# Re-spacing the projection fill schedule for the last two dilated head pairs in layer 0 attention

A Trainium2 kernel in raw Bass, reviewed for correctness before it was run.

## The reference

~~~python
import math
import jax, jax.numpy as jnp
from jax import lax
import numpy as np
D_MODEL = 1024
BATCH = 1
SEQ = 1024
DEPTH = 2
N_MEM = 256
HEAD_DIM = 64
N_DIL_HEADS = 12
DIL_WIDTH = N_DIL_HEADS * HEAD_DIM
DIL_PATTERNS = ((128, 1), (512, 4), (2048, 16))
BLOCK = 128
N_SGU_GROUPS = 12
SGU_GROUP_DIM = 64
SGU_WIDTH = N_SGU_GROUPS * SGU_GROUP_DIM
CHUNK = 128
N_MEM_HEADS = 4
MEM_WIDTH = N_MEM_HEADS * HEAD_DIM
MIX_WIDTH = DIL_WIDTH + MEM_WIDTH
D_FF = ((-(-8 * D_MODEL // 3) + 255) // 256) * 256
DN_ALPHA = (2 * DEPTH) ** 0.25
DN_BETA = (8 * DEPTH) ** -0.25
N_A = (DEPTH + 1) // 2
N_B = DEPTH // 2
IN_A = 3 * DIL_WIDTH + MEM_WIDTH
IN_B = 2 * SGU_WIDTH + MEM_WIDTH
LN_EPS = 1e-5
kernel_name = "hybrid_dilated_gmlp_memory_deepnorm"
def layer_norm(x, g, b):
    xf = x.astype(jnp.float32)
    mu = xf.mean(-1, keepdims=True)
    var = jnp.square(xf - mu).mean(-1, keepdims=True)
    y = (xf - mu) * lax.rsqrt(var + LN_EPS)
    return (y * g.astype(jnp.float32) + b.astype(jnp.float32)).astype(x.dtype)
def alibi_slopes(n):
    return jnp.exp2(-8.0 * (jnp.arange(n, dtype=jnp.float32) + 1.0) / n)
def band_pattern(q, k, v, slopes, window, dil):
    B, S, H, Dh = q.shape
    steps_max = window // dil
    L = S // dil
    n_blk = -(-L // BLOCK)
    Lp = n_blk * BLOCK
    def sub(t):
        return t.reshape(B, L, dil, H, Dh)
    qs = jnp.pad(sub(q), ((0, 0), (0, Lp - L), (0, 0), (0, 0), (0, 0)))
    qs = qs.reshape(B, n_blk, BLOCK, dil, H, Dh)
    def banded_keys(t):
        tp = jnp.pad(sub(t), ((0, 0), (BLOCK, Lp - L), (0, 0), (0, 0), (0, 0)))
        prev = tp[:, :Lp].reshape(B, n_blk, BLOCK, dil, H, Dh)
        cur = tp[:, BLOCK:].reshape(B, n_blk, BLOCK, dil, H, Dh)
        return jnp.concatenate([prev, cur], axis=2)
    kb = banded_keys(k)
    vb = banded_keys(v)
    s = jnp.einsum('bnqrhd,bnkrhd->bnrhqk', qs, kb).astype(jnp.float32) * (Dh ** -0.5)
    qi = jnp.arange(BLOCK)[:, None]
    ki = jnp.arange(2 * BLOCK)[None, :]
    steps = qi + BLOCK - ki
    key_idx = (jnp.arange(n_blk) * BLOCK)[:, None, None] - BLOCK + ki[None]
    valid = (steps >= 0) & (steps <= steps_max) & (key_idx >= 0)
    bias = -slopes[:, None, None] * (steps * dil).astype(jnp.float32)[None]
    s = s + bias[None, None, None]
    s = jnp.where(valid[None, :, None, None], s, -jnp.inf)
    m = s.max(-1, keepdims=True)
    p = jnp.exp(s - m)
    den = p.sum(-1)
    lse = m[..., 0] + jnp.log(den)
    o = jnp.einsum('bnrhqk,bnkrhd->bnqrhd', p.astype(v.dtype), vb)
    o = o / jnp.moveaxis(den, -1, 2)[..., None].astype(o.dtype)
    o = o.reshape(B, Lp, dil, H, Dh)[:, :L].reshape(B, S, H, Dh)
    lse = jnp.moveaxis(lse, -1, 2).reshape(B, Lp, dil, H)[:, :L].reshape(B, S, H)
    return o, lse
def dilated_attention(q, k, v):
    slopes = alibi_slopes(q.shape[2])
    outs, lses = [], []
    for window, dil in DIL_PATTERNS:
        o, lse = band_pattern(q, k, v, slopes, window, dil)
        outs.append(o)
        lses.append(lse)
    w = jax.nn.softmax(jnp.stack(lses, 0), axis=0).astype(q.dtype)
    return jnp.einsum('pbsh,pbshd->bshd', w, jnp.stack(outs, 0))
def causal_chunk_sgu(u, v, ln_g, ln_b, w_s, b_s):
    B, S, _ = v.shape
    v = layer_norm(v, ln_g, ln_b)
    vc = v.reshape(B, S // CHUNK, CHUNK, N_SGU_GROUPS, SGU_GROUP_DIM)
    ws = w_s * jnp.tril(jnp.ones((CHUNK, CHUNK), w_s.dtype))
    mixed = jnp.einsum('gts,bnsgc->bntgc', ws, vc) + b_s.T[None, None, :, :, None]
    return u * mixed.reshape(B, S, SGU_WIDTH)
def memory_attention(qm, mk, mv):
    s = jnp.einsum('bshd,bmhd->bhsm', qm, mk).astype(jnp.float32) * (HEAD_DIM ** -0.5)
    p = jax.nn.softmax(s, axis=-1).astype(mv.dtype)
    return jnp.einsum('bhsm,bmhd->bshd', p, mv)
def setup_inputs(seed: int = 0) -> dict:
    key = jax.random.key(seed)
    ks = jax.random.split(key, 18)
    f32 = jnp.float32
    D = D_MODEL
    def nrm(k, shape, scale):
        return jax.random.normal(k, shape, f32) * scale
    return {
        "x": nrm(ks[0], (BATCH, SEQ, D), 1.0),
        "mem": nrm(ks[1], (BATCH, N_MEM, D), 1.0),
        "a_w_in": nrm(ks[2], (N_A, D, IN_A), D ** -0.5),
        "b_w_in": nrm(ks[3], (N_B, D, IN_B), D ** -0.5),
        "sgu_ln_g": 1.0 + nrm(ks[4], (N_B, SGU_WIDTH), 0.02),
        "sgu_ln_b": nrm(ks[5], (N_B, SGU_WIDTH), 0.02),
        "sgu_w_s": nrm(ks[6], (N_B, N_SGU_GROUPS, CHUNK, CHUNK), CHUNK ** -0.5),
        "sgu_b_s": 1.0 + nrm(ks[7], (N_B, N_SGU_GROUPS, CHUNK), 0.02),
        "w_mem_kv": nrm(ks[8], (DEPTH, D, 2 * MEM_WIDTH), D ** -0.5),
        "w_out": nrm(ks[9], (DEPTH, MIX_WIDTH, D), DN_BETA * MIX_WIDTH ** -0.5),
        "ln_mix_g": 1.0 + nrm(ks[10], (DEPTH, D), 0.02),
        "ln_mix_b": nrm(ks[11], (DEPTH, D), 0.02),
        "w_gate": nrm(ks[12], (DEPTH, D, D_FF), D ** -0.5),
        "w_up": nrm(ks[13], (DEPTH, D, D_FF), D ** -0.5),
        "w_down": nrm(ks[14], (DEPTH, D_FF, D), DN_BETA * D_FF ** -0.5),
        "ln_ffn_g": 1.0 + nrm(ks[15], (DEPTH, D), 0.02),
        "ln_ffn_b": nrm(ks[16], (DEPTH, D), 0.02),
    }
def reference(x, mem, a_w_in, b_w_in, sgu_ln_g, sgu_ln_b, sgu_w_s, sgu_b_s, w_mem_kv, w_out,
              ln_mix_g, ln_mix_b, w_gate, w_up, w_down, ln_ffn_g, ln_ffn_b):
    B, S, _ = x.shape
    for i in range(DEPTH):
        j = i // 2
        mk, mv = jnp.split(mem @ w_mem_kv[i], 2, axis=-1)
        mk = mk.reshape(B, N_MEM, N_MEM_HEADS, HEAD_DIM)
        mv = mv.reshape(B, N_MEM, N_MEM_HEADS, HEAD_DIM)
        if i % 2 == 0:
            h = x @ a_w_in[j]
            q, k, v, qm = jnp.split(h, [DIL_WIDTH, 2 * DIL_WIDTH, 3 * DIL_WIDTH], axis=-1)
            hs = (B, S, N_DIL_HEADS, HEAD_DIM)
            mix = dilated_attention(q.reshape(hs), k.reshape(hs), v.reshape(hs)).reshape(B, S, DIL_WIDTH)
        else:
            h = x @ b_w_in[j]
            u, v, qm = jnp.split(h, [SGU_WIDTH, 2 * SGU_WIDTH], axis=-1)
            mix = causal_chunk_sgu(jax.nn.gelu(u), jax.nn.gelu(v), sgu_ln_g[j], sgu_ln_b[j],
                                   sgu_w_s[j], sgu_b_s[j])
        mo = memory_attention(qm.reshape(B, S, N_MEM_HEADS, HEAD_DIM), mk, mv).reshape(B, S, MEM_WIDTH)
        y = jnp.concatenate([mix, mo], axis=-1) @ w_out[i]
        x = layer_norm(DN_ALPHA * x + y, ln_mix_g[i], ln_mix_b[i])
        f = (jax.nn.silu(x @ w_gate[i]) * (x @ w_up[i])) @ w_down[i]
        x = layer_norm(DN_ALPHA * x + f, ln_ffn_g[i], ln_ffn_b[i])
    return x
_drawn_inputs = setup_inputs
def setup_inputs(seed=0):
    import zlib
    import numpy as np
    out = dict(_drawn_inputs(seed))
    spreads = {}
    factors = {}
    for name, (base, spread) in spreads.items():
        noise = np.random.default_rng([zlib.crc32(name.encode()), seed]).standard_normal(out[name].shape)
        drawn = base * np.exp(spread * noise) if base else spread * noise
        out[name] = __import__('jax').numpy.asarray(drawn.astype(out[name].dtype))
    for name, factor in factors.items():
        out[name] = (out[name] * factor).astype(out[name].dtype)
    return out
~~~

## The kernel before

This version passed the check below.

Parts that the change does not touch are left out, as marked.

~~~python
import numpy as np
import concourse.bass as bass
import concourse.mybir as mybir
F32 = mybir.dt.float32
F32R = mybir.dt.float32r
ALU = mybir.AluOpType
ACT = mybir.ActivationFunctionType
P = 128
S = 1024
D = 1024
M = 256
HD = 64
NT = S // P
KT = D // P
DIL_W = 768
MEM_W = 256
NDP = DIL_W // P
NMP = MEM_W // P
FF = 2816
NG = DIL_W // HD
NCH = FF // (2 * P)
ALPHA = float((2 * 2) ** 0.25)
EPS = 1e-5
PATTERNS = ((128, 1), (512, 4), (2048, 16))
UNIT = 1024
WS = 6
RS = 2
QSCALE = HD ** -0.5
U_MEM = (0, 98)
U_DIL = 6
U_V, U_U = 104, 110
U_OUT = (24, 116)
U_FFN = (32, 124)
U_END = 190
KB = 1024
A_XTH, A_XTL, A_XR = 0, 32 * KB, 64 * KB
A_WH, A_WL, A_RAW = 96 * KB, 120 * KB, 144 * KB
A_MV, A_MO, A_X = 152 * KB, 176 * KB, 184 * KB
A_SMALL = 206 * KB
# ... lines 40 to 47 left out
def build(nc, a, out):
# ... lines 49 to 52 left out
    def sem(name):
        if name not in sems:
            sems[name] = nc.alloc_semaphore(name)
# ... lines 56 to 58 left out
    XR = at("XR", [P, NT, D], F32, A_XR)
# ... lines 60 to 66 left out
    RB = at("RB", [P, 2, 2, HD], F32, A_WL + 19 * KB + 512)
# ... lines 68 to 72 left out
    MO = at("MO", [P, NMP, S], F32, A_MO)
# ... lines 74 to 99 left out
    B = at("B", [P, 2, S], F32, A_X + 12 * KB)
# ... lines 101 to 105 left out
    hidl = at("hidl", [P, 2, S], F32R, A_MV + 8 * KB)
    silu = at("silu", [P, 2, 512], F32, A_MO)
    hid = at("hid", [P, 2, 512], F32, A_MO + 4 * KB)
    V = at("V", [P, NT, DIL_W], F32, A_MV)
    WSh = at("WSh", [P, NG, P], F32R, A_X)
    WSl = at("WSl", [P, NG, P], F32R, A_X + 6 * KB)
    wsraw = at("wsraw", [P, NG, P], F32, A_X + 12 * KB)
    sgb = at("sgb", [P, 2, DIL_W], F32, A_X + 12 * KB)
    VSh = at("VSh", [P, 2, NT, HD], F32R, A_X + 12 * KB)
    VSl = at("VSl", [P, 2, NT, HD], F32R, A_X + 16 * KB)
    ub = at("ub", [P, 2, M], F32, A_X + 20 * KB)
    small_at = [A_SMALL]
    def small(name, shape):
        n = 4 * int(np.prod(shape[1:]))
        t = at(name, shape, F32, small_at[0])
        small_at[0] += -(-n // 32) * 32
        return t
    ident = small("ident", [P, P])
    mneg = small("mneg", [P, 16])
    den = small("den", [P, 16])
    st = small("st", [P, NT, 3, 6])
    mv = small("mv", [P, NT, 2])
    rstd = small("rstd", [P, NT])
    nmr = small("nmr", [P, NT])
    bst = small("bst", [P, NG])
    gcol = small("gcol", [P, 2, KT])
    eps = small("eps", [P, 1])
    zcol = small("zcol", [P, 1])
    rden = small("rden", [P, 4])
    tick = small("tick", [P, 16])
    ps = nc.alloc_psum_tensor("ps", [P, 8 * 512], F32)
    def bank(b, n=512, off=0):
        return ps[:, 512 * b + off:512 * b + off + n]
    def cols(w, c0):
        return w[:, bass.ds(c0, P)].rearrange("(k p) c -> p k c", p=P)
    def load(sp, u, src):
        if not (isinstance(u, int) and u < RS):
            sp.wait_ge(split_done, u - RS + 1)
        slot = load.turn % RS
        load.turn += 1
        dst = raw[:, slot, :]
        if len(src.shape) == 3:
            dst = dst.rearrange("p (k c) -> p k c", c=P)
        sp.dma_start(dst, src).then_inc(raw_landed[slot], 16)
    load.turn = 0
    split_done = sem("split_done")
    raw_landed = [sem(f"raw_landed{i}") for i in range(RS)]
    def used(u, c=None):
        for L in range(2):
            v = u - U_MEM[L]
            if 0 <= v < 3 * NMP:
                return projected(v // 3 + 8 * L, "qkv"[v % 3])
            v = u - U_OUT[L]
            if 0 <= v < KT:
                return go[L]("product", 16 * (v // 2 + 1))
            v = u - U_FFN[L]
            if 0 <= v < 6 * NCH:
                c, j = (v // 6, v % 6) if c is None else (c, v)
                if j < 4:
                    return gf[L]("up", 4 * c + 3 + j // 2)
                return gf[L]("product", 16 * (c + 1))
        v = u - U_DIL
        if 0 <= v < 3 * NDP:
            return projected(v // 3 + NMP, "qkv"[v % 3])
        if u < U_U:
            return sem("vproj_product"), NT * ((u - U_V) // 2 + 1)
        return sem("uproj_product"), NT * ((u - U_U) // 2 + 1)
    def slot_of(u):
        if u < U_OUT[0]:
            return u % 3
        if u < U_MEM[1]:
            return u % WS
        return [2, 3, 4, 0, 1, 2][u - U_MEM[1]] if u < U_V else (u - U_V) % WS
    def user_before(u):
        return max((v for v in range(u) if slot_of(v) == slot_of(u)), default=None)
    def split(pool, u, before=None, turn=None, rounds=None, slot=None):
        if slot is None:
            slot = slot_of(u)
            before = user_before(u) if before is None else before
        turn = u % RS if turn is None else turn
        pool.wait_ge(raw_landed[turn], 16 * (u // RS + 1) if rounds is None else 16 * rounds)
        if before is not None:
            pool.wait_ge(*(before if isinstance(before, tuple) else used(before)))
        nc.gpsimd.tensor_tensor(Wh[:, slot, :], raw[:, turn, :], zcol[:, 0:1].to_broadcast([P, UNIT]),
                                ALU.add).then_inc(high_done, 1)
        pool.wait_ge(high_done, u + 1)
        nc.gpsimd.tensor_tensor(Wl[:, slot, :], raw[:, turn, :], Wh[:, slot, :].bitcast(F32),
                                ALU.subtract).then_inc(split_done, 1)
    high_done = sem("high_done")
    def three(dst, wh, wl, xh, xl, first, last):
        nc.tensor.matmul(dst, wh, xh, start=first, stop=False)
        nc.tensor.matmul(dst, wh, xl, start=False, stop=False)
        return nc.tensor.matmul(dst, wl, xh, start=False, stop=last)
    def wtile(slot, k):
        return Wh[:, slot, k * P:(k + 1) * P], Wl[:, slot, k * P:(k + 1) * P]
    def rows_in(dst, slot, xh, xl, lo, n):
        for k in range(KT):
            wh, wl = wtile(slot, k)
            mm = three(dst, wh, wl, xh[:, k, lo:lo + n], xl[:, k, lo:lo + n], k == 0, k == KT - 1)
        return mm
    PAIRS = [("mem", 0), ("mem", 1)] + [("dil", p) for p in range(NDP)] + [("mem", 2), ("mem", 3)]
    STREAMS = (range(0, 8), range(8, 10))
    SU = 2
    RECIP_AT = 3
    def kind_of(g):
        return PAIRS[g][0]
    def layer_of(g):
        return 0 if g < 8 else 1
    def buf(g):
        return Buf0 if g < 8 else Buf1
    def tile_of(n):
        return 2 * (n // 4) + n % 2, (n // 2) % 2
    def width(kind, n):
        return M if kind == "mem" else P * (tile_of(n)[0] + 1)
    def items(kind):
        found = []
        for s in range(8):
            nk = 2 if kind == "mem" else 2 * (s // 2) + 2
            for lo in range(0, nk, 2):
                found.append((s, lo, lo == 0, lo + 2 >= nk))
        return found
    def item_of(kind, s):
        return max(i for i, it in enumerate(items(kind)) if it[0] == s)
    def blocks(kind, it):
        s, lo, _, last = it
        every = [(k, ab) for k in range(2) for ab in range(2)]
        return [x for x in every if not (kind == "dil" and last and x == (1, 0))]
    def n_units(kind, n):
        return 1 if kind == "mem" or n < 8 else 2
    def nh(kind):
        return 1 if kind == "mem" else 2
    ITEMS = [sum(len(items(kind_of(x))) for x in range(g)) for g in range(len(PAIRS) + 1)]
    UNITS = [sum(n_units(kind_of(x), n) for x in range(g) for n in range(16)) for g in range(len(PAIRS) + 1)]
    KV = [sum(nh(kind_of(x)) for x in range(g)) for g in range(len(PAIRS) + 1)]
    def unit(g, n, h):
        return UNITS[g] + sum(n_units(kind_of(g), m) for m in range(n)) + h
    def tile_before(g, n, h):
        owners = [16 * x + m for x in range(g + 1) for m in range(16) for _ in range(n_units(kind_of(x), m))]
        return owners[unit(g, n, h) - SU]
    def unit_cols(g, n, h):
        w = width(kind_of(g), n)
        return (w if w <= 512 else 512) if h == 0 else w - 512
    def probs_of(g, n, c0, c1):
        G = 16 * g + n
        if kind_of(g) == "mem":
            return Pm[G % 6 // 3][:, G % 3 * M + c0:G % 3 * M + c1]
        return Pd[G % 4][:, c0:c1]
    def probs_free(g, n):
        if kind_of(g) == "mem":
            before = 16 * g + n - 6
            if before < (0 if g < 8 else 128):
                return None
        elif g == NMP and n < 4:
            return at_("turned", ITEMS[g]) if n == 3 else None
        else:
            before = 16 * g + n - 4
        g1, n1 = before // 16, before % 16
        return at_("turned", ITEMS[g1] + item_of(kind_of(g1), n1 // 2) + 1)
    def at_(name, value=None):
        s = sem(f"att_{name}")
        return s if value is None else (s, value)
    def own(hd):
        return slice(HD * hd, HD * hd + HD)
    def other(hd):
        return own(1 - hd)
    def weight_unit(g, what):
        kind, p = PAIRS[g]
        return (U_MEM[layer_of(g)] + 3 * (p % NMP) if kind == "mem" else U_DIL + 3 * p) + "qkv".index(what)
    def rank(g, what, h):
        return 2 * g + h if what == "q" else KV[g] + h
    def projected(g, what):
        return at_(f"{what}_proj", 2 * g + 2 if what == "q" else KV[g + 1])
    GROUPS = [(what, g, h) for g in range(len(PAIRS)) for h in range(2) for what in "qkv"
              if what == "q" or h < nh(kind_of(g))]
    def evacuated(what, g, h):
        r = rank(g, what, h) + 1
        return at_("v_low", r) if what == "v" else at_(f"{what}_low", 2 * r)
    def proj_bank(g, what, h):
        return 6 if (what, g) in (("v", 0), ("v", 8)) else 2 + GROUPS.index((what, g, h)) % 2
    def proj_cols(g, what):
        return M if what != "q" and kind_of(g) == "mem" else 512
    def v_slot(g, t):
        if g >= 8:
            return 2 * (g % 2) + t
        return 4 * (g % 2) + t if t < 4 else 4 + t
    def spread(what, g, h, first, parts):
        ends = [sum(parts[:n]) for n in range(len(parts) + 1)]
        return {first + n: (what, g, h, ends[n], ends[n + 1]) for n in range(len(parts))}
    def plan(g, i):
        if g == 0:
            fills = [spread("q", 0, 1, 0, (4, 4)), spread("q", 1, 0, 3, (4, 4)), spread("k", 1, 0, 5, (8,)),
                     spread("v", 1, 0, 6, (8,)), spread("turn", 1, 0, 7, (8,)), spread("q", 1, 1, 7, (8,))]
        elif g == 1:
            fills = [spread("q", 2, 0, 1, (4, 4)), spread("k", 2, 0, 3, (4, 4)), spread("v", 2, 0, 5, (4, 4)),
                     spread("turn", 2, 0, 7, (8,)), spread("q", 2, 1, 7, (8,))]
        elif g == 8:
            fills = [spread("q", 8, 1, 0, (4, 4)), spread("q", 9, 0, 2, (4, 4)), spread("k", 9, 0, 4, (8,)),
                     spread("v", 9, 0, 5, (8,)), spread("turn", 9, 0, 6, (8,)), spread("q", 9, 1, 6, (4, 4))]
        elif g == 9:
            fills = []
        else:
            if g == 2:
                fills = [spread("k", g, 1, 0, (4, 4)), spread("v", g, 1, 2, (4, 4)), spread("turn", g, 1, 5, (8,))]
            else:
                fills = [spread("v", g, 1, 0, (4, 4)), spread("turn", g, 1, 3, (8,))]
            if g < 7:
                fills += [spread("q", g + 1, 0, 4, (3, 3, 2)) if g == 2 else spread("q", g + 1, 0, 2, (3, 3, 2)),
                          spread("k", g + 1, 0, 7, (3, 3, 2)) if g == 2 else spread("k", g + 1, 0, 5, (3, 3, 2)),
                          spread("v", g + 1, 0, 10, (3, 3, 2)) if g == 2 else spread("v", g + 1, 0, 8, (2, 2, 2, 2)),
                          spread("turn", g + 1, 0, 13, (8,)),
                          spread("q", g + 1, 1, 13, (4, 4)) if g == 2 else spread("q", g + 1, 1, 12, (3, 3, 2)),
                          spread("k", g + 1, 1, 15, (2, 2, 2, 2))]
        return [f[i] for f in fills if i in f]
    def stream(L):
        return [(g, i) for g in STREAMS[L] for i in range(len(items(kind_of(g))))]
    def closing(L, j):
        seq = stream(L)
        if 0 <= j < len(seq):
            g, i = seq[j]
            s, last = items(kind_of(g))[i][0], items(kind_of(g))[i][3]
            if last and s % 2 == 1:
                return g, s // 2
        return None
    LEAD = {"mem": 2, "dil": 1}
    def leads(L):
        steps = [(g, x) for g in STREAMS[L] for x in range(8)]
        seq = stream(L)
        made = 1
        soon, early, late = ([[] for _ in seq] for _ in range(3))
        for q, (g, x) in enumerate(steps):
            its = [j for j, (g2, i) in enumerate(seq) if g2 == g and items(kind_of(g))[i][0] == x]
            while made < len(steps) and made - q <= LEAD[kind_of(steps[made][0])]:
                one, two = [(steps[made][0], 2 * steps[made][1] + ab) for ab in range(2)]
                if len(its) > 1:
                    early[its[0]].append(one)
                    late[its[1]].append(two)
                elif not soon[its[0]]:
                    early[its[0]].append(one)
                    soon[its[0]].append(two)
                else:
                    late[its[0]] += [one, two]
                made += 1
        return [(steps[0][0], 0), (steps[0][0], 1)], soon, early, late
    def proj_pe(pe, what, g, h, k0, k1):
        u = weight_unit(g, what)
        n = proj_cols(g, what)
        if k0 == 0:
            pe.wait_ge(split_done, u + 1)
            if GROUPS.index((what, g, h)) >= 2 and (what, g) not in (("v", 0), ("v", 8)):
                pe.wait_ge(*evacuated(*GROUPS[GROUPS.index((what, g, h)) - 2]))
        for k in range(k0, k1):
            wh, wl = wtile(slot_of(u), k)
            if n == M:
                xh, xl = memTh[:, k, :], memTl[:, k, :]
            else:
                xh, xl = XTh[:, k, h * 512:h * 512 + 512], XTl[:, k, h * 512:h * 512 + 512]
            mm = three(bank(proj_bank(g, what, h), n), wh, wl, xh, xl, k == 0, k == KT - 1)
        if k1 == KT:
            mm.then_inc(at_(f"{what}_proj"), 1)
    def v_turn_pe(pe, g, h):
        r = rank(g, "v", h)
        pe.wait_ge(*at_("v_copied", r + 1))
        for t in range(proj_cols(g, "v") // P):
            mm = nc.tensor.transpose(bank(proj_bank(g, "v", h), P, t * P), buf(g).vT[:, t * P:(t + 1) * P], ident[:, :])
        mm.then_inc(at_("v_turned"), 1)
    def fill_pe(pe, steps):
        for what, g, h, k0, k1 in steps:
            if what == "turn":
                v_turn_pe(pe, g, h)
            elif k1 > k0:
                proj_pe(pe, what, g, h, k0, k1)
    def split_steps(steps):
        first, second = [], []
        for what, g, h, k0, k1 in steps:
            m = (k0 + k1 + 1) // 2
            if what == "turn":
                second.append((what, g, h, k0, k1))
            else:
                first.append((what, g, h, k0, m))
                second.append((what, g, h, m, k1))
        return first, second
    def scores_pe(pe, g, n):
        kind, bf = kind_of(g), buf(g)
        qt, hd = tile_of(n)
        if n in (0, 8):
            pe.wait_ge(*at_("q_again", 2 * (2 * g + n // 8 + 1)))
            pe.wait_ge(*at_("q_low", 2 * (2 * g + n // 8 + 1)))
        if n == 0 or (n == 8 and kind == "dil"):
            pe.wait_ge(*at_("k_low", 2 * (KV[g] + n // 8 + 1)))
        for h in range(n_units(kind, n)):
            u = unit(g, n, h)
            if u >= SU:
                pe.wait_ge(*at_("logits", tile_before(g, n, h) + 1))
            nb = max(256, unit_cols(g, n, h))
            K = bf.K(g, hd, h)[:, 0:nb]
            nc.tensor.matmul(bank(u % SU, nb), bf.Qh[:, hd, qt * P:(qt + 1) * P], K, start=True, stop=False)
            nc.tensor.matmul(bank(u % SU, nb), bf.Ql[:, hd, qt * P:(qt + 1) * P], K, start=False,
                             stop=True).then_inc(at_("scores"), 1)
    def turn_probs_pe(pe, g, i):
        kind, it = kind_of(g), items(kind_of(g))[i]
        s, lo, first, last = it
        gi = ITEMS[g] + i
        if first:
            pe.wait_ge(*at_("probs", 16 * g + 2 * s + 2))
        if gi >= 2:
            pe.wait_ge(*at_("pt_low", gi - 1))
        for x, (k, ab) in enumerate(blocks(kind, it)):
            mm = nc.tensor.transpose(bank(4 + gi % 2, P, x * P),
                                     probs_of(g, 2 * s + ab, (lo + k) * P, (lo + k + 1) * P), ident[:, :])
        mm.then_inc(at_("turned"), 1)
    def pt_block(gi):
        return 1 + 4 * (gi % 2)
    def pv_pe(pe, g, i):
        kind, it, bf = kind_of(g), items(kind_of(g))[i], buf(g)
        s, lo, first, last = it
        gi = ITEMS[g] + i
        c, hd = s // 2, s % 2
        C = 4 * g + c
        pe.wait_ge(*at_("pt_low", gi + 1))
        if i == 0:
            pe.wait_ge(*at_("v_low", KV[g] + 1))
        if lo == 4:
            pe.wait_ge(*at_("v_low", KV[g] + 2))
        if first and hd == 0 and C >= 2:
            pe.wait_ge(*at_("mixed", C - 1))
        dst = bank(6 + C % 2, 2 * P, 256 * hd)
        b = pt_block(gi)
        for k in range(2):
            V = bf.Vs[:, v_slot(g, lo + k), hd, :]
            ends = last and k == 1
            cols = slice(0, b + 3, b + 2) if ends and kind == "dil" else slice(b + 2 * k, b + 2 * k + 2)
            nc.tensor.matmul(dst, V, PTh[:, cols, :], start=first and k == 0, stop=False)
            mm = nc.tensor.matmul(dst, V, PTl[:, cols, :], start=False, stop=ends)
        mm.then_inc(at_("pv"), 1)
    def recip_pe(pe, g, c):
        C = 4 * g + c
        pe.wait_ge(*at_("rden", C + 1))
        pe.wait_ge(*at_("summed", C + 1))
        for q in range(2):
            mm = nc.tensor.transpose(bank(6 + C % 2, P, q * P), RB[:, q, :, :].rearrange("p a d -> p (a d)"), ident[:, :])
        mm.then_inc(at_("rden_turned"), 1)
    def attention_pe(pe, L, ready=lambda g, i: None):
        seq = stream(L)
        begin, soon, early, late = leads(L)
        for g, n in begin:
            scores_pe(pe, g, n)
        for j in range(len(seq) + 4):
            if j < len(seq):
                g, i = seq[j]
                ready(g, i)
                one, two = split_steps(plan(g, i))
                for t in early[j]:
                    scores_pe(pe, *t)
                turn_probs_pe(pe, g, i)
                for t in soon[j]:
                    scores_pe(pe, *t)
            if closing(L, j - RECIP_AT):
                recip_pe(pe, *closing(L, j - RECIP_AT))
            if j < len(seq):
                fill_pe(pe, one)
                for t in late[j]:
                    scores_pe(pe, *t)
            if 1 <= j <= len(seq):
                pv_pe(pe, *seq[j - 1])
            if j < len(seq):
                fill_pe(pe, two)
    def q_act(act, g, h):
        bf = buf(g)
        cs = slice(h * 512, h * 512 + 512)
        b = bank(proj_bank(g, "q", h))
        act.wait_ge(*at_("q_proj", rank(g, "q", h) + 1))
        for hd in range(2):
            nc.scalar.activation(bf.Qh[own(hd), hd, cs], b[own(hd), :], ACT.Copy, scale=QSCALE).then_inc(at_("q_high"), 1)
        for hd in range(2):
            act.wait_ge(*at_("q_high", 2 * rank(g, "q", h) + hd + 1))
            nc.scalar.activation(bf.Qh[other(hd), hd, cs], bf.Qh[own(hd), hd, cs].bitcast(F32),
                                 ACT.Copy).then_inc(at_("q_again"), 1)
    def k_act(act, g, h):
        n = proj_cols(g, "k")
        b = bank(proj_bank(g, "k", h), n)
        act.wait_ge(*at_("k_proj", rank(g, "k", h) + 1))
        for hd in range(2):
            nc.scalar.activation(buf(g).K(g, hd, h)[own(hd), 0:n], b[own(hd), :], ACT.Copy).then_inc(at_("k_high"), 1)
    def v_act(act, g, h):
        n = proj_cols(g, "v")
        act.wait_ge(*at_("v_proj", rank(g, "v", h) + 1))
        nc.scalar.activation(buf(g).vT[:, 0:n], bank(proj_bank(g, "v", h), n), ACT.Copy).then_inc(at_("v_copied"), 1)
    def v_high_act(act, g, h):
        m = proj_cols(g, "v") // P
        t = v_slot(g, 4 * h)
        src = bank(proj_bank(g, "v", h), m * P).rearrange("p (t a d) -> p t a d", a=2, d=HD)
        act.wait_ge(*at_("v_turned", rank(g, "v", h) + 1))
        for hd in range(2):
            nc.scalar.activation(buf(g).Vs[:, t:t + m, hd, own(hd)], src[:, :, hd, :], ACT.Copy).then_inc(at_("v_high"), 1)
    def evacuate_act(act, steps):
        for what, g, h, k0, k1 in steps:
            if what == "turn":
                v_high_act(act, g, h)
            elif k1 == KT:
                {"q": q_act, "k": k_act, "v": v_act}[what](act, g, h)
    def exp_act(act, g, n):
        act.wait_ge(*at_("logits", 16 * g + n + 1))
        p = probs_of(g, n, 0, width(kind_of(g), n))
        nc.scalar.activation(p, p, ACT.Exp, bias=mneg[:, n:n + 1], scale=-1.0,
                             accum_out=den[:, n:n + 1]).then_inc(at_("probs"), 1)
    def pt_high_act(act, g, i):
        gi = ITEMS[g] + i
        act.wait_ge(*at_("turned", gi + 1))
        if gi >= 2:
            act.wait_ge(*at_("pv", gi - 1))
        n = len(blocks(kind_of(g), items(kind_of(g))[i]))
        b = pt_block(gi)
        nc.scalar.activation(PTh[:, b:b + n, :], bank(4 + gi % 2, n * P).rearrange("p (k q) -> p k q", q=P),
                             ACT.Copy).then_inc(at_("pt_high"), 1)
    def rden_act(act, g, c):
        C = 4 * g + c
# ... lines 522 to 526 left out
    def o_copy_act(act, g, c):
        C = 4 * g + c
# ... lines 529 to 556 left out
    def k_dve(dve, g, h):
        n = proj_cols(g, "k")
        for hd in range(2):
            K = buf(g).K(g, hd, h)
# ... lines 561 to 573 left out
    def evacuate_dve(dve, steps):
        for what, g, h, k0, k1 in steps:
            if what == "turn":
                v_dve(dve, g, h)
            elif k1 == KT and what != "v":
                {"q": q_dve, "k": k_dve}[what](dve, g, h)
    def logits_dve(dve, g, n):
# ... lines 581 to 601 left out
    def rden_dve(dve, g, c):
        C = 4 * g + c
# ... lines 604 to 607 left out
    def halves_dve(dve, g, c):
        C = 4 * g + c
# ... lines 610 to 616 left out
    def mix_dve(dve, g, c):
        C = 4 * g + c
# ... lines 619 to 737 left out
    DVE_GAIN, DVE_SHIFT = (7,), (1, 3, 5, 6, 7)
# ... lines 739 to 743 left out
    UNITS_AT = {5: (0, 1, 2, 3), 6: (4, 5, 6, 7)}
# ... lines 745 to 766 left out
    def final_dve(dve, q):
        g = gf[1]
        if q in DVE_GAIN:
            dve.wait_ge(*g("normed", q + 1))
            nc.vector.tensor_tensor(XR[:, q, :], XR[:, q, :], gb[:, 0, :], ALU.mult).then_inc(sem("final_gain"), 1)
            dve.wait_ge(sem("final_gain"), DVE_GAIN.index(q) + 1)
        elif q in DVE_SHIFT:
            dve.wait_ge(*g("gained", q + 1))
        if q in DVE_SHIFT:
# ... lines 776 to 826 left out
    NORM = {"row_turned": 2 * KT, "affine": 2 * KT, "xt_high": 2 * KT, "xt_low": 2 * KT, "stats": NT, "root": NT,
            "rstd": NT, "normed": NT, "gained": NT, "shifted": NT, "ln_self": 3 * NT, "gb_landed": 32,
            "col_landed": 32}
    OUT = {**NORM, **{x: NT // 2 for x in ("gained", "shifted", "odd_gained", "odd_shifted")}, "product": 16 * KT // 2, "added": 16 * KT // 2}
    FFN = {**NORM, "product": 16 * NCH, "added": 16 * NCH,
# ... lines 832 to 915 left out
    def wide_pe(pe, g, u, n):
# ... lines 917 to 919 left out
        if n >= 4:
            pe.wait_ge(*g("gelu", n - 3))
        elif g is gup:
            pe.wait_ge(*gvp("gelu", 3 * NT - 3 + n))
        s0 = slot_of(u + 2 * j)
# ... lines 925 to 932 left out
    MIX_AT = {3: (0, 1, 2, 3), 4: (4, 5), 5: (6, 7), 6: (8, 9), 7: (10, 11)}
# ... lines 934 to 962 left out
    def sgu_act(act):
# ... lines 964 to 997 left out
        load_gb(act, go[1], a["ln_mix_g"][1], a["ln_mix_b"][1], gb)
        def turn(t):
            ts = slice(t * P, (t + 1) * P)
            turn_act(act, gup, t, DIL_W // P, 4)
            nc.scalar.activation(XTh[:, 6:8, ts], MO[:, :, ts], ACT.Copy).then_inc(gup("mo_high"), 1)
        for n in range(7, 3 * NT):
            gelu(n)
            if n >= 2 * NT + 2:
                turn(n - 2 * NT - 2)
        turn(NT - 2)
        turn(NT - 1)
    def sgu_dve(dve):
        for n in range(3 * NT):
# ... lines 1011 to 1040 left out
        for n in sorted(MIX_AT):
# ... lines 1042 to 1050 left out
            gated(n - 2)
        def turn(t):
            ts = slice(t * P, (t + 1) * P)
            turn_dve(dve, gup, t, DIL_W // P, 4)
# ... lines 1055 to 1057 left out
        for n in range(6, 3 * NT):
            gated(n)
            if n >= 2 * NT + 2:
                turn(n - 2 * NT - 2)
        turn(NT - 2)
        turn(NT - 1)
    def sgu_start(pool):
        pool.wait_ge(*gsg("ws_landed", 16))
# ... lines 1066 to 1071 left out
    X_FROM = [0, 1, 2, 4, 6, 8]
    X_PARTS = len(X_FROM) - 1
    MIX_ORDER = [0, 1, 2, 3, 4, 6, 7, 5]
# ... lines 1075 to 1400 left out
_INS = ["x", "mem", "a_w_in", "b_w_in", "sgu_ln_g", "sgu_ln_b", "sgu_w_s", "sgu_b_s", "w_mem_kv", "w_out",
        "ln_mix_g", "ln_mix_b", "w_gate", "w_up", "w_down", "ln_ffn_g", "ln_ffn_b"]
def kernel(**inputs):
# ... lines 1404 to 1408 left out
    a = {n: nc.dram_tensor(f"in_{n}", v.shape, mybir.dt.from_np(v.dtype), kind="ExternalInput").ap()
         for n, v in arrays.items()}
    out = nc.dram_tensor("out_0", (1, S, D), F32, kind="ExternalOutput").ap()
# ... lines 1412 to 1415 left out
~~~

## The change

The plan of projection work that fills the tensor engine between attention items is rewritten with one explicit branch per kind of pair. Pairs 2 to 5 keep their old schedule. Pair 6 now projects only the first half of pair 7's q, k and v, spread more thinly. Pair 7, which previously had almost no fill work, projects its own second half inside its own attention, so the matmul load is more even over the last two pairs.

~~~diff
--- before.py
+++ after.py
@@ -302,20 +302,25 @@
             fills = [spread("q", 8, 1, 0, (4, 4)), spread("q", 9, 0, 2, (4, 4)), spread("k", 9, 0, 4, (8,)),
                      spread("v", 9, 0, 5, (8,)), spread("turn", 9, 0, 6, (8,)), spread("q", 9, 1, 6, (4, 4))]
         elif g == 9:
             fills = []
+        elif g == 2:
+            fills = [spread("k", g, 1, 0, (4, 4)), spread("v", g, 1, 2, (4, 4)), spread("turn", g, 1, 5, (8,)),
+                     spread("q", g + 1, 0, 4, (3, 3, 2)), spread("k", g + 1, 0, 7, (3, 3, 2)),
+                     spread("v", g + 1, 0, 10, (3, 3, 2)), spread("turn", g + 1, 0, 13, (8,)),
+                     spread("q", g + 1, 1, 13, (4, 4)), spread("k", g + 1, 1, 15, (2, 2, 2, 2))]
+        elif g < 6:
+            fills = [spread("v", g, 1, 0, (4, 4)), spread("turn", g, 1, 3, (8,)),
+                     spread("q", g + 1, 0, 2, (3, 3, 2)), spread("k", g + 1, 0, 5, (3, 3, 2)),
+                     spread("v", g + 1, 0, 8, (2, 2, 2, 2)), spread("turn", g + 1, 0, 13, (8,)),
+                     spread("q", g + 1, 1, 12, (3, 3, 2)), spread("k", g + 1, 1, 15, (2, 2, 2, 2))]
+        elif g == 6:
+            fills = [spread("v", g, 1, 0, (4, 4)), spread("turn", g, 1, 3, (8,)),
+                     spread("q", g + 1, 0, 2, (2, 2, 2, 2)), spread("k", g + 1, 0, 7, (2, 2, 2, 2)),
+                     spread("v", g + 1, 0, 12, (2, 2, 2, 2)), spread("turn", g + 1, 0, 18, (8,))]
         else:
-            if g == 2:
-                fills = [spread("k", g, 1, 0, (4, 4)), spread("v", g, 1, 2, (4, 4)), spread("turn", g, 1, 5, (8,))]
-            else:
-                fills = [spread("v", g, 1, 0, (4, 4)), spread("turn", g, 1, 3, (8,))]
-            if g < 7:
-                fills += [spread("q", g + 1, 0, 4, (3, 3, 2)) if g == 2 else spread("q", g + 1, 0, 2, (3, 3, 2)),
-                          spread("k", g + 1, 0, 7, (3, 3, 2)) if g == 2 else spread("k", g + 1, 0, 5, (3, 3, 2)),
-                          spread("v", g + 1, 0, 10, (3, 3, 2)) if g == 2 else spread("v", g + 1, 0, 8, (2, 2, 2, 2)),
-                          spread("turn", g + 1, 0, 13, (8,)),
-                          spread("q", g + 1, 1, 13, (4, 4)) if g == 2 else spread("q", g + 1, 1, 12, (3, 3, 2)),
-                          spread("k", g + 1, 1, 15, (2, 2, 2, 2))]
+            fills = [spread("q", g, 1, 0, (4, 4)), spread("k", g, 1, 2, (4, 4)), spread("v", g, 1, 4, (2, 2, 2, 2)),
+                     spread("turn", g, 1, 9, (8,))]
         return [f[i] for f in fills if i in f]
     def stream(L):
         return [(g, i) for g in STREAMS[L] for i in range(len(items(kind_of(g))))]
     def closing(L, j):
~~~

## The check

The check is the build for the chip, then a run in the instruction-level simulator with its race detector on. The run must end, and the outputs must be finite and agree with the reference within bounds. The ways it can end:

A. it passes
B. a data race: two accesses to the same memory (SBUF, PSUM or DRAM) that nothing orders, a PSUM bank conflict among them
C. a semaphore race: a wait that different increments can meet, or an increment or clear that is not ordered with a wait and can change what the wait sees
D. deadlock or hang: instructions wait on each other for ever, whether the build finds the cycle, the simulator stops, or the run times out
E. NaN or inf turns up in an output or on the way
F. wrong values: finite, but they differ from the reference by more than the check allows
G. a read of memory that was never written or still holds another tile's data, or an access out of bounds
H. the build refuses the kernel: no space, an operand or instruction that the hardware rules do not allow, or a check of the builder such as low-precision accumulation
I. the chip stops the program with an error

## The review, before the run

**What moved.** For `g` in 2..5 the new branches give the same fills as the old code. The real changes are `g == 6` and the final `else`, which is `g == 7`. Groups (q,7,1) and (k,7,1) move from pair 6 into pair 7, and (v,7,1) moves from items 0–1 of pair 7 to items 4–7. Its turn moves from item 3 to item 9.

**Item numbering for a dilated pair.** `items("dil")` gives 20 items as (s, lo): 0:(0,0), 1:(1,0), 2:(2,0), 3:(2,2), 4:(3,0), 5:(3,2), 6:(4,0), 7:(4,2), 8:(4,4), 9:(5,0), and so on to 19. All new spread indices, up to 18, lie inside this range. Every k range sums to 8, so no projection is left unfinished.

**Deadline for q and k of the second half.** `scores_pe(7, 8)` waits for q_again, q_low and k_low of h=1. With `LEAD["dil"] = 1` it sits in `early` of item 4. (q,7,1) ends at item 1 and (k,7,1) at item 3, one step earlier. The passing version already has that spacing: (k,1,0) ends at item 5 of pair 0, and pair 1's first scores are `early` at item 6. Safe.

**Deadline for v of the first half.** The turn for (7,0) is at item 18 of pair 6. `pv_pe(7, 0)` runs during item 1 of pair 7. Safe.

**Deadline for v of the second half (least trusted).** `pv_pe` contains `if lo == 4: pe.wait_ge(*at_("v_low", KV[g] + 2))`. `KV[7]` is 1+1+2·5 = 12, so the wait is for v_low ≥ 14. By `evacuated`, v_low rises once per v group. Ranks 0 to 12 supply 13, and the fourteenth can come only from (v,7,1).

The first item with lo == 4 is item 8. `attention_pe` issues `pv_pe(pe, *seq[j - 1])`, so this wait is reached in the step for item 9. That step runs in the order `fill_pe(pe, one)`, late scores, `pv_pe` of item 8, `fill_pe(pe, two)`.

The new plan has `spread("turn", g, 1, 9, (8,))`. `split_steps` always puts a turn in `second`, so `v_turn_pe(7, 1)` comes after the `pv_pe` that needs its result.

The chain closes on itself. PE waits for v_low = 14. That needs the low part on VectorE, which follows the high part, and `v_high_act` waits for v_turned ≥ 14. That increment sits on the transpose in `v_turn_pe(7, 1)`, behind the stalled wait in PE's own in-order stream. No other v group can supply the count, since layer 1's v groups come later. The old turn at item 3, and item 5 for pair 2, left room; at item 8 or earlier it would still work.

**Projection banks.** `proj_pe` waits for the group two earlier in `GROUPS`. New PE order is q,k,v of (7,0), then q,k,v of (7,1), which matches `GROUPS`. (k,7,1) waits for v_low of (7,0), whose turn was at item 18 of pair 6. No reversal there.

**Buffers.** Writes to Qh, K, vT and the V slots of pair 7 all happen later than before relative to pair 6's readers. (q,7,0) finishes at item 5, after the last scores on those columns (`late` of item 3). Slots 8–11 for t ≥ 4 are rewritten after pair 6's last pv. Safe.

**Weight slots.** Units 21–23 are now held longer. `split` waits on `projected(7, ...)` through `user_before`, so units 24–26 are merely later. XTh and XTl are read until item 7 of pair 7 instead of item 1. The code that later overwrites them is not shown, which leaves a small race risk.

**Numerics and build.** No operand, shape, dtype or accumulation flag changes.

Chances: A 3, B 2, C 1, D 92, E 0, F 1, G 1, H 0, I 0.

Forecast: D.

## The result

The version deadlocked.

~~~text
DeadlockException: Deadlock detected!
simulate(): machine quiescent with 47 timeline(s) still parked — deadlock:
  core 0 I-10675: parked on SemWait { wait: SyncWait { sync_type: semaphore, id: 156, ant_name: Some("att_v_turned"), wait_mode: sem_ge_imm, wait_value: Some(14), wait_reg: None }, receive_overhead_ns: 8 }
  core 0 I-10676: parked on DeviceAcquire { device: Engine { engine: Activation, component: WAIT_STAGE }, role: OTHER, parts: DeviceParts { mask: 65535, mode: 0 } }
  core 0 I-10678: parked on DeviceAcquire { device: Engine { engine: Activation, component: WAIT_STAGE }, role: OTHER, parts: DeviceParts { mask: 65535, mode: 0 } }
  core 0 I-12805: parked on SemWait { wait: SyncWait { sync_type: semaphore, id: 192, ant_name: Some("att_v_high"), wait_mode: sem_ge_imm, wait_value: Some(28), wait_reg: None }, receive_overhead_ns: 7 }
  core 0 I-12806: parked on DeviceAcquire { device: Engine { engine: DVE, component: WAIT_STAGE }, role: OTHER, parts: DeviceParts { mask: 65535, mode: 0 } }
  core 0 I-12808: parked on DeviceAcquire { device: Engine { engine: DVE, component: WAIT_STAGE }, role: OTHER, parts: DeviceParts { mask: 65535, mode: 0 } }
  core 0 I-12810: parked on DeviceAcquire { device: Engine { engine: DVE, component: WAIT_STAGE }, role: OTHER, parts: DeviceParts { mask: 65535, mode: 0 } }
  core 0 I-202: parked on SemWait { wait: SyncWait { sync_type: semaphore, id: 107, ant_name: Some("att_scores"), wait_mode: sem_ge_imm, wait_value: Some(176), wait_reg: None }, receive_overhead_ns: 0 }
  core 0 I-4422: parked on DeviceAcquire { device: Engine { engine: PE, component: WAIT_STAGE }, role: OTHER, parts: DeviceParts { mask: 65535, mode: 0 } }
  core 0 I-4422: parked on SemWait { wait: SyncWait { sync_type: semaphore, id: 163, ant_name: Some("att_v_low"), wait_mode: sem_ge_imm, wait_value: Some(14), wait_reg: None }, receive_overhead_ns: 29 }
  core 0 I-4423: parked on DeviceAcquire { device: Engine { engine: PE, component: WAIT_STAGE }, role: OTHER, parts: DeviceParts { mask: 65535, mode: 0 } }
  core 0 I-4424: parked on DeviceAcquire { device: Engine { engine: PE, component: WAIT_STAGE }, role: OTHER, parts: DeviceParts { mask: 65535, mode: 0 } }
  core 0 I-4425: parked on DeviceAcquire { device: Engine { engine: PE, component: WAIT_STAGE }, role: OTHER, parts: DeviceParts { mask: 65535, mode: 0 } }
  core 0 I-4427: parked on DeviceAcquire { device: Engine { engine: PE, component: WAIT_STAGE }, role: OTHER, parts: DeviceParts { mask: 65535, mode: 0 } }
[cut]
~~~

## The repair

A later version passed the same check. Against the failing version:

~~~diff
--- before.py
+++ after.py
@@ -312,20 +312,20 @@
             fills = [spread("v", g, 1, 0, (4, 4)), spread("turn", g, 1, 3, (8,)),
                      spread("q", g + 1, 0, 2, (3, 3, 2)), spread("k", g + 1, 0, 5, (3, 3, 2)),
                      spread("v", g + 1, 0, 8, (2, 2, 2, 2)), spread("turn", g + 1, 0, 13, (8,)),
                      spread("q", g + 1, 1, 12, (3, 3, 2)), spread("k", g + 1, 1, 15, (2, 2, 2, 2))]
         elif g == 6:
             fills = [spread("v", g, 1, 0, (4, 4)), spread("turn", g, 1, 3, (8,)),
                      spread("q", g + 1, 0, 2, (2, 2, 2, 2)), spread("k", g + 1, 0, 7, (2, 2, 2, 2)),
                      spread("v", g + 1, 0, 12, (2, 2, 2, 2)), spread("turn", g + 1, 0, 18, (8,))]
         else:
-            fills = [spread("q", g, 1, 0, (4, 4)), spread("k", g, 1, 2, (4, 4)), spread("v", g, 1, 4, (2, 2, 2, 2)),
-                     spread("turn", g, 1, 9, (8,))]
+            fills = [spread("q", g, 1, 0, (4, 4)), spread("k", g, 1, 2, (4, 4)), spread("v", g, 1, 4, (3, 3, 2)),
+                     spread("turn", g, 1, 8, (8,))]
         return [f[i] for f in fills if i in f]
     def stream(L):
         return [(g, i) for g in STREAMS[L] for i in range(len(items(kind_of(g))))]
     def closing(L, j):
         seq = stream(L)
         if 0 <= j < len(seq):
             g, i = seq[j]
             s, last = items(kind_of(g))[i][0], items(kind_of(g))[i][3]
             if last and s % 2 == 1:
~~~

## Why

The fault is the last entry of the new branch for pair 7, `spread("turn", g, 1, 9, (8,))`. It places the transposes of the second half of v one step too late in the tensor engine's stream.

**Which item needs that half.** For a dilated pair, `items` lists (s, lo) as 0:(0,0), 1:(1,0), 2:(2,0), 3:(2,2), 4:(3,0), 5:(3,2), 6:(4,0), 7:(4,2), 8:(4,4). Item 8 is the first with lo equal to 4. In `pv_pe` it meets `if lo == 4:` and then `pe.wait_ge(*at_("v_low", KV[g] + 2))`. `KV[7]` is 2 for the two memory pairs plus 2 × 5 for pairs 2 to 6, which is 12, so the wait asks for 14.

**Code order on PE.** In `attention_pe`, the step for item 9 of pair 7 runs `fill_pe(pe, one)`, then the late scores, then `pv_pe(pe, *seq[j - 1])` for item 8, then `fill_pe(pe, two)`. `split_steps` always appends a turn to `second`. The waiter, `pv_pe` of item 8, therefore comes first. The transposes of `v_turn_pe(pe, 7, 1)`, whose last one increments v_turned, come after it in the same in-order stream.

**The closed chain.** `evacuated` gives one v_low count per v group. Group (v,7,1) has rank 13, so it supplies the fourteenth.
- PE waits for att_v_low ≥ 14 (I-4422).
- VectorE waits for att_v_high ≥ 28 (I-12805). `v_high_act` increments that semaphore twice per group, and 2 × 14 is 28.
- ScalarE waits for att_v_turned ≥ 14 (I-10675), which is `rank + 1` in `v_high_act`.
- The fourteenth v_turned increment sits on PE behind the first wait.

The three values in the message match these counts. The body of `v_dve` is left out, so its wait is read from the message. I-202 waits for att_scores ≥ 176. That is `UNITS[8]`, 2 × 16 + 6 × 24, every score unit of layer 0. Pair 7's remaining scores are also behind the stalled PE, so that wait is a consequence. The other parked PE, Activation and DVE entries shown hold for their engine's wait stage; the rest of the list is cut.

**The repair.** The line that removes the cycle is `spread("turn", g, 1, 8, (8,))`. The turn now runs at the end of the step for item 8, and `pv_pe` of item 8 runs in the step for item 9. The producer then precedes the waiter on PE, which is a cure by program order.

The repair also changes v to `(3, 3, 2)`, so the projection ends at item 6 instead of 7 and leaves ScalarE more time to copy vT before the turn. By the PE order shown, this is not what breaks the cycle. With `(2, 2, 2, 2)` the projection would still end one step before a turn at item 8, and pairs 0 and 8 already use such a one-step gap. Whether the turn change alone passes is not run, and the ScalarE and VectorE loops that order the evacuations are left out.

The branches for pairs 2 to 6 are the same in the failing and the passing version. The q and k entries of pair 7 are also unchanged by the repair. None of them causes the deadlock.

## On a chip

A chip would hang as well. The Trainium skill's page "TensorE: Matmul & The Clock Gate" says matmuls stay in program order and only weight loads are pulled ahead, so the transposes could not overtake the stalled PV matmul. The page "Debugging Trainium Hangs" lists unsatisfiable semaphore waits as a cause of hangs; no chip run is shown.

## The review in hindsight

The review found the fault and forecast the right letter. The deciding step was to enumerate the items of a dilated pair, find item 8 as the first with lo equal to 4, and then read the order inside one step of `attention_pe`. Knowing that `split_steps` puts a turn in `second` settled that `v_turn_pe(7, 1)` comes after the `pv_pe` that needs it. The counts it worked out, v_low 14 and v_turned 14, are the ones in the message.

One remark was too loose: "at item 8 or earlier it would still work". With v spread as `(2, 2, 2, 2)` from item 4, the projection ends at item 7. A turn at item 6 or before would stand ahead of its own projection on PE and wait for v_copied, which is another wait of PE on itself. The remark needed a lower bound as well as an upper one.

## What to carry to other kernels

When work is moved later in a software-pipelined schedule, find the first consumer's semaphore wait and compare its place with the producer's place in the same engine's stream, down to the order of calls inside one step. Follow the round trip through the other engines: if an engine waits on a result that starts with its own later instruction, the kernel deadlocks whatever the timing. A consumer delayed by one step, such as `pv_pe` on `seq[j - 1]`, leaves room on its own engine for the producer in the same step as its item but not in the next one, when the producer is issued after it within a step; the producer's own inputs and the order on the other engines still have to be checked.
